# A change to a kernel

A Trainium2 kernel in raw Bass. Each change is traced through the code before it is run; then its result is given, and at the end why.

## The inputs

From the reference program:

~~~python
D_MODEL = 2048
BATCH = 1
SEQ = 256
DEPTH = 1
NSA_HEADS = 16
NSA_GROUPS = 4
NSA_HEADS_PER_GROUP = NSA_HEADS // NSA_GROUPS
NSA_HEAD_DIM = 64
NSA_ROPE_DIM = NSA_HEAD_DIM // 4
CMP_BLOCK = 32
CMP_STRIDE = 16
CMP_HIDDEN = 256
SEL_BLOCK = 64
SEL_TOPK = 16
WINDOW = 512
N_NSA_BRANCHES = 3
MLA_HEADS = 16
MLA_Q_RANK = 512
MLA_KV_RANK = 256
MLA_NOPE_DIM = 64
MLA_ROPE_DIM = 32
MLA_V_DIM = 64
PEER_HEADS = 8
PEER_N_KEYS = 128
PEER_N_EXPERTS = PEER_N_KEYS * PEER_N_KEYS
PEER_QUERY_DIM = 256
PEER_TOPK = 16
PEER_TOKEN_BLOCK = 128
N_BRANCHES = 2
ROPE_THETA = 500000.0
NORM_EPS = 1e-6
Q_BLOCK = 128
SEL_Q_BLOCK = 32
NEG_INF = -1e30
FORCE_BONUS = 1e4
IN_SIZES = (NSA_HEADS * NSA_HEAD_DIM,
            N_NSA_BRANCHES * 2 * NSA_GROUPS * NSA_HEAD_DIM,
            N_NSA_BRANCHES * NSA_HEADS,
            MLA_Q_RANK,
            MLA_KV_RANK,
            MLA_ROPE_DIM,
            N_BRANCHES * D_MODEL)
IN_COLS = sum(IN_SIZES)
~~~

The reference program's inputs, by name, type and shape:

~~~text
x: float32 [1, 256, 2048]
c: float32 [1, 2048]
positions: int32 [1, 256]
ada_w: float32 [1, 2048, 12288]
ada_b: float32 [1, 12288]
attn_pre_g: float32 [1, 2048]
attn_post_g: float32 [1, 2048]
w_in: float32 [1, 2048, 7504]
cmp_pe: float32 [1, 2, 32, 64]
cmp_w1: float32 [1, 2, 2048, 256]
cmp_b1: float32 [1, 2, 256]
cmp_w2: float32 [1, 2, 256, 64]
mla_q_norm_g: float32 [1, 512]
mla_w_q_up: float32 [1, 512, 1536]
mla_kv_norm_g: float32 [1, 256]
mla_w_kv_up: float32 [1, 256, 2048]
w_branch_nsa: float32 [1, 1024, 2048]
w_branch_mla: float32 [1, 1024, 2048]
w_out: float32 [1, 2048, 2048]
ffn_pre_g: float32 [1, 2048]
ffn_post_g: float32 [1, 2048]
peer_w_q: float32 [1, 2048, 2048]
peer_sub_keys: float32 [1, 8, 2, 128, 128]
peer_u: float32 [1, 16384, 2048]
peer_v: float32 [1, 16384, 2048]
~~~

## The kernel

This version passes the check below. Parts that the changes do not touch are left out, as marked.

~~~python
from contextlib import ExitStack
import numpy as np
import concourse.bass as bass
from concourse import mybir
ALU = mybir.AluOpType
ACT = mybir.ActivationFunctionType
AX_X = mybir.AxisListType.X
F32 = mybir.dt.float32
F32R = mybir.dt.float32r
I32 = mybir.dt.int32
U32 = mybir.dt.uint32
P = 128
D = 2048
SEQ = 256
NT = SEQ // P
KD = D // P
NC = 512
HEADS, GROUPS, HD = 16, 4, 64
# ... lines 19 to 31 left out
GM0 = KR0 + MROPE
EPS = 1e-6
NEG = -1e30
# ... lines 35 to 44 stand in the diff
NSEG = 6
TWO_PI = 2.0 * np.pi
PI_PARTS = (6.28125, 0.0019340515136718750, 1.2556659146e-06)
# ... lines 48 to 51 left out
        self.eng, self.sem, self.n = eng, sem, 0
# ... lines 53 to 58 left out
    def link(self, ins):
        self.did(ins)
        self.wait()
def build(nc, x, c, positions, ada_w, ada_b, attn_pre_g, attn_post_g, w_in, cmp_pe, cmp_w1, cmp_b1, cmp_w2,
          mla_q_norm_g, mla_w_q_up, mla_kv_norm_g, mla_w_kv_up, w_branch_nsa, w_branch_mla, w_out,
          ffn_pre_g, ffn_post_g, peer_w_q, peer_sub_keys, peer_u, peer_v, out):
    mod_dram = nc.dram_tensor("mod_rows", [4, D], F32).ap()
# ... lines 66 to 74 left out
    v_tab = peer_v.rearrange("l e d -> (l e) d")
    with ExitStack() as ctx:
        def sem(name):
            return ctx.enter_context(nc.semaphore(name))
        KW = 256
        AR, WR, PR, GR, ER, FR, ACCR, IR, SR, TR = 16, 32, 27, 32, 32, 32, 8, 8, 6, 4
# ... lines 81 to 83 left out
        o_a = 0
        o_g = o_a + AR * KW
        o_e = o_g + GR * KW
        o_c = o_e + ER * KW
        o_f = o_c + ACCR * KW
        o_p = o_f + FR * KW
        o_i = o_p + PR * KW
        o_w = o_i + IR * KW
        o_s = o_w + WR * KW
        o_t = o_s + SR * KW
        def at(off, *dims):
            n = int(np.prod(dims))
            v = arena[:, off:off + n]
            names = ["a", "b", "c", "d", "e"][:len(dims)]
            if len(dims) > 1:
                v = v.rearrange("p (" + " ".join(names) + ") -> p " + " ".join(names), **dict(zip(names, dims)))
            return v
        def split_at(name, off, *dims, dt=F32R):
            return nc.alloc_sbuf_tensor_at(name, [P, *dims], dt, offset=arena_at + 4 * off)
        hT = at(o_a, KD, SEQ)
        wring = at(o_w, WSLOTS, 2, NC)
        w1ring = at(o_w, WSLOTS, 4, CH)
        proj = at(o_p, NT, GM0)
        gates = at(o_g, NT, 2, D)
        x_tok = at(o_g, NT, D)
        X0 = at(o_g + 16 * KW, NT, D)
        ada_ring = at(o_e, ADA_SLOTS, D)
        mod_const = at(o_f, 3, KD)
        mod_cols = at(o_f + KW, 2, KD)
        acc = at(o_c, D)
# ... lines 114 to 116 left out
        partial = [at(o_f + 2 * KW + i * NT * (GM0 - G0), NT, GM0 - G0) for i in range(4)]
        kdup = at(o_f, 2, NT, GROUPS, 2, HD)
        k2dup = at(o_f + 8 * KW, 2, NT, GROUPS, 2, HD)
        KT2 = at(o_f + 16 * KW, 2, GROUPS, SEQ)
        cmpX = at(o_f + 24 * KW, 2, CB // 2, GROUPS * NCMP)
        ropeT = at(o_g + 2 * KW, 4, NT, HEADS, 8)
        cmpHrep = at(o_g + 6 * KW, 2, GROUPS, 4, 32)
        cmpH = at(o_g + 10 * KW, 2, GROUPS * NCMP)
        cmpB = at(o_g + 26 * KW, CH)
        cmpN = at(o_g + 27 * KW, CH)
        qg_row = at(o_g + 11 * KW, MQ)
        kvg_row = at(o_g + 13 * KW, MKV)
        csc = at(o_g + 14 * KW, NT * HEADS, NCMP)
        Pc = at(o_g + 18 * KW, NT, HEADS, 32)
        w2k = at(o_g + 22 * KW, 2, 2, HD)
        w2v = at(o_g + 23 * KW, 2, HD)
        lat_junk = at(o_g + 24 * KW, MQ)
        krst = at(o_g + 31 * KW, NT, MD)
        qT = at(o_e + 16 * KW, NT, PAIRS, P)
        kT = at(o_e + 24 * KW, 2, GROUPS, SEQ)
        v_keep = at(o_f + 16 * KW, NT, 2, GROUPS * HD)
        qm = at(o_f + 20 * KW, NT, HEADS * MD)
        kvm = at(o_p, NT, HEADS * 2 * MN)
        mT = at(o_p + 16 * KW, 2, 3 * P)
        kz = at(o_f + 8 * KW, 2, GROUPS, 2, P)
        vz = at(o_f + 20 * KW, 2, GROUPS, 3 * HD)
        vcz = at(o_f + 26 * KW, GROUPS, 2, P)
        kcz = at(o_f + 30 * KW, GROUPS, 2, 16)
        s_prob = [at(o_s, 2, 2 * P), at(o_s, 2, 4 * P)]
        probT = [at(o_s + 2 * KW, 2, 2 * P), at(o_f + 20 * KW, 2, 4 * P)]
        vc = at(o_s + 4 * KW, GROUPS, HD)
        PcT = at(o_t, NT, GROUPS, P)
        oT = [at(o_f, 2 * PAIRS, P), at(o_f + 8 * KW, 2 * PAIRS, P)]
        wide = at(o_w, WSLOTS, 2 * NC)
        wide2 = at(o_p, W2SLOTS, 2 * NC)
        merged = [at(o_a, D), at(o_e + 24 * KW, D)]
        mergedT = [at(o_a + 8 * KW, KD, P), at(o_f + 16 * KW, KD, P)]
        y, h2T = merged, mergedT
        X = [at(o_g, D), at(o_g + 16 * KW, D)]
        h2 = [at(o_g + 8 * KW, D), at(o_g + 24 * KW, D)]
        gate_a_row = [at(o_c, D), at(o_f + 24 * KW, D)]
        scale_f_row, shift_f_row = at(o_e, D), at(o_e + 8 * KW, D)
        ys = at(o_f + 8 * KW, D)
# ... lines 160 to 162 left out
        shift_k = at(o_f + 20 * KW, 4, P)
        diag_r = at(o_f + 22 * KW, P)
        sk_raw = at(o_i, 2 * PH, P)
        skT = at(o_p + 19 * KW, 2 * PH, NK)
        ada_late = at(o_p + 19 * KW, D)
        scores = [at(o_i, PH, 2 * NK), at(o_e + 24 * KW, PH, 2 * NK)]
        sst = at(o_s + 5 * KW, 2, NK)
        cand = at(o_s + 5 * KW, TOPK, TOPK)
        stmp = at(o_t, 2 * NK)
        onehot = at(o_t, 2, TOPK, TOPK)
# ... lines 173 to 182 stand in the diff
        i12_all = [at(o_e + 18 * KW + 2 * P, 2, PH * TOPK), at(o_e + 20 * KW + 2 * P, 2, PH * TOPK)]
        hot1 = [at(o_s + 2 * KW * i, 4, NK) for i in range(2)]
        hot2 = [[at(o_t + 2 * KW, 4, NK), at(o_e + 22 * KW, 4, NK)], [at(o_t + 2 * KW, 4, NK), at(o_t, 4, NK)]]
# ... lines 186 to 188 left out
        ident = sb("ident", [P, P])
        ones = sb("ones", [P, P])
        causal = sb("causal", [P, 2 * P])
# ... lines 192 to 205 left out
        cstat = sb("cstat", [P, 4, NT * HEADS])
        sums, stat = cstat[:, 0, 0:12].rearrange("p (a b) -> p a b", a=3), cstat[:, 1, 0:8]
# ... lines 208 to 212 left out
        ysq = sb("ysq", [P, NT, D // NC])
        mod_rows_sb = sb("mod_rows_sb", [P, 2, NC])
        mod_bias, mod_gain = mod_rows_sb[:, 0, :], mod_rows_sb[:, 1, :]
# ... lines 216 to 223 stand in the diff
        topi = sb("topi", [P, 3, TOPK], U32)
        topf = sb("topf", [P, 2, TOPK])
        ab_u = sb("ab_u", [P, 2, TOPK], U32)
# ... lines 227 to 234 left out
        PS = ctx.enter_context(nc.psum_tensor("PS", [P, 8, 512], F32))
# ... lines 236 to 242 left out
        w_landed = [sem(f"w_landed{i}") for i in range(WSLOTS)]
        w_used = sem("w_used")
# ... lines 245 to 268 left out
        rows_set, modrow_in = sem("rows_set"), sem("modrow_in")
# ... lines 270 to 279 left out
        norm_in = sem("norm_in")
        sk_in, sk_tr, sk_out = sem("sk_in"), sem("sk_tr"), sem("sk_out")
# ... lines 282 to 288 stand in the diff
                                                          sem("diag_ready"))
        stat_in, stat_out = sem("stat_in"), sem("stat_out")
        hot_ready, hot_scaled, a_in, a_out = sem("hot_ready"), sem("hot_scaled"), sem("a_in"), sem("a_out")
# ... lines 292 to 294 left out
        QTRS = D // NC
# ... lines 296 to 314 left out
        W_BR = W_G5 + 2 * 8
        GATES = (0, 6, 1, 2, 3, 4, 5, 7)
        MIX = 3 * 4 * 8
        def w2_landed(i):
            return 16 * (len(range(i % W2SLOTS, W_BR + MIX, WSLOTS)) + i // W2SLOTS + 1)
# ... lines 320 to 323 left out
        Q_AT = ((73, 82, MIX, MIX + 2), (82, 88, MIX, MIX + 2))
        SC_AT = ((74, 85, MIX + 1, MIX + 3), (85, 91, MIX + 1, MIX + 3))
        QUERIES, NARROW = 64, 16
        LAST_OUT = 4
        NSA_UNITS = PAIRS * 2
        UNITS = NSA_UNITS + PAIRS
        OUTS = GROUPS + PAIRS
        SLOTS = PH * TOPK
# ... lines 332 to 339 left out
        def mix_slot(i):
            if i < 64:
                return MIX1 + i // 2
            return H2_SLOT + 1 + (i - 64) // 2 if i < MIX else H2_SLOT + 17 + i - MIX
# ... lines 344 to 355 stand in the diff
            c0, n = q % 2 * 2 * NC, STEPS[q][1] * P
            return acc[:, c0:c0 + 2 * n]
# ... lines 358 to 370 left out
        def _(sp):
            for t in range(NT):
                sp.dma_start(X0[:, t, :], x_v[:, t, :]).then_inc(x_in, 16)
            def load(m, src, cols=NC):
                if m >= WSLOTS:
                    sp.wait_ge(w_used, m - WSLOTS + 1)
                sp.dma_start(wring[:, m % WSLOTS, :, 0:cols], src).then_inc(w_landed[m % WSLOTS], 16)
# ... lines 378 to 380 left out
            for m, (q, kind, k) in enumerate(FIRST):
                sp.wait_ge(ada_used, 1 + m * 4 // 5)
                if kind == TAILS:
                    load(m, win_v[:, k:k + 2, TAIL0:GM0], TAIL)
                else:
                    if m >= WSLOTS:
                        sp.wait_ge(w_used, m - WSLOTS + 1)
                    c0 = (MAIN[0] if kind == WIDE23 else MAIN[2]) * NC
                    sp.dma_start(wide[:, m % WSLOTS, :], win_v[:, k, c0:c0 + 2 * NC]).then_inc(w_landed[m % WSLOTS], 16)
            load_chunk(W_C3, MAIN[3] * NC)
            load_chunk(W_C4, MAIN[4] * NC)
            for k in range(8):
                m = W_CMP + k
                sp.wait_ge(w_used, m - WSLOTS + 1)
                sp.dma_start(w1ring[:, m % WSLOTS, :, :],
                             w1_v[:, k % 2, 4 * (k // 2):4 * (k // 2) + 4, :]).then_inc(w_landed[m % WSLOTS], 16)
# ... lines 397 to 411 left out
            def mod_row(dst, k, landed):
                sp.dma_start(dst, mod_dram[k, :].partition_broadcast(P)).then_inc(landed, 16)
            for i in range(MIX):
                m = W_BR + i
                sp.wait_ge(w_used, m - WSLOTS + 1)
                if QUERIES <= i < QUERIES + NARROW:
                    n, k = (i - QUERIES) // 8, 2 * ((i - QUERIES) % 8)
                    sp.dma_start(wring[:, m % WSLOTS, :, :], wpq_v[:, k:k + 2, n * NC:(n + 1) * NC]).then_inc(
                        w_landed[m % WSLOTS], 16)
                else:
                    sp.dma_start(wide[:, m % WSLOTS, :], mix_src(i)).then_inc(w_landed[m % WSLOTS], 16)
                if i == 7:
                    sp.wait_ge(ada_cols, len(STEPS) + 4)
                    sp.wait_ge(mod_stored, 16)
                    mod_row(gate_a_row[0], 0, row_in[0])
                if i == 15:
                    sp.wait_ge(mod_stored, 16 * 4)
                    sp.dma_start(sk_raw, peer_sub_keys.rearrange("l h s n d -> n (l h s) d")).then_inc(sk_in, 16)
                    mod_row(scale_f_row, 2, scale_in)
                if i == 23:
                    mod_row(shift_f_row, 1, shift_in)
                    sp.wait_ge(weighed, UNITS)
                    sp.dma_start(shift_k[0:4, :, :], mod_dram[1, :].rearrange("(a b d) -> b a d", a=4, b=4)).then_inc(shift_in, 16)
                if i == 39:
                    sp.wait_ge(merged_ready, 4)
                    sp.dma_start(X[0], x_v[:, 0, :]).then_inc(x2_in[0], 16)
            sp.wait_ge(weighed, 2 * UNITS)
            sp.dma_start(mod_rows[0:16, :], mod_dram[0:4, :].rearrange("k (n c) -> (k n) c", n=4)).then_inc(row_in[1], 16)
            for i in range(MIX):
                if i >= W2SLOTS:
                    sp.wait_ge(w2_used, i - W2SLOTS + 1)
                sp.dma_start(wide2[:, i % W2SLOTS, :], mix_src(i)).then_inc(w_landed[i % W2SLOTS], 16)
# ... lines 444 to 458 stand in the diff
            sp.dma_start(out_v[:, 0, :], X[0]).then_inc(out_stored, 16)
            for n, k in enumerate((2, 3, 0, 1)):
                cols = slice(k * NC, (k + 1) * NC)
                sp.wait_ge(out_ready, n + 2)
                sp.dma_start(out_v[:, 1, cols], X[1][:, cols]).then_inc(out_stored, 16)
            sp.wait_ge(out_stored, 16 * (1 + D // NC))
        @block.gpsimd
        def _(pool):
            ch = Chain(pool, pool_done)
            def ada_first(n):
# ... lines 469 to 473 left out
                for seg in range(2):
                    c0 = seg * D + k0 * P
                    pool.dma_start(place[:, :, seg, :], ada_v[:, j:j + rows_, c0:c0 + s * P]).then_inc(
                        ada_in[n % ADA_SLOTS], 16)
            def ada_row(r):
# ... lines 479 to 482 left out
                elif r > ADA_NSA + 2:
# ... lines 484 to 486 left out
                pool.dma_start(ada_place(r), ada_v[:, j, seg * D:(seg + 1) * D]).then_inc(
                    ada_in[ada_slot(r)[0]], 16)
            ada_first(0)
            pool.memset(ident[:, :], 0.0).then_inc(pool_done, 1)
            pool.memset(ones[:, :], 1.0).then_inc(pool_done, 1)
            pool.memset(causal[:, :], 0.0).then_inc(pool_done, 1)
# ... lines 493 to 496 left out
            pool.affine_select(out=ident[:, :], in_=ident[:, :], compare_op=ALU.not_equal, fill=1.0, base=0,
                               pattern=[[-1, P]], channel_multiplier=1).then_inc(consts, 1)
            pool.affine_select(out=causal[:, P:2 * P], in_=causal[:, P:2 * P], compare_op=ALU.is_ge, fill=NEG, base=0,
# ... lines 500 to 559 left out
            v_halves = peer_v.rearrange("l e (h d) -> (l e h) d", h=D // (D - CD))
            def fetch(tab, dst, idx, landed):
                pool.indirect_dma_start(dst, None, tab, bass.IndirectOffsetOnAxis(ap=idx, axis=0)).then_inc(landed, 16)
            def u_row(i):
                t, k = i // ROWS, i % ROWS
                if i % TOPK == 0:
                    pool.wait_ge(idx_ready, i // TOPK + 1)
                if i == 0:
                    pool.wait_ge(merged_ready, 4)
                elif i == 1:
                    pool.wait_ge(y_mul, 4)
                elif i == 4:
                    pool.wait_ge(x1_ready[0], 1)
                elif i < 5:
                    pool.wait_ge(h2_ready[0], 1)
                elif i < RING:
                    pool.wait_ge(w_used, W_BR + MIX)
# ... lines 577 to 604 stand in the diff
            with nc.allow_non_contiguous_dma("a few hundred words"):
                act.dma_start(ccol[:, :], c.rearrange("o (p j) -> (o p) j", p=P)).then_inc(c_in, 16)
            with nc.allow_non_contiguous_dma("a few hundred words"):
                act.dma_start(pos_i[:, :], positions.rearrange("o (t p) -> p (o t)", p=P)).then_inc(small_in, 16)
            act.dma_start(cmp_rows[0:32, :], cmp_pe.rearrange("l s (i e) d -> (l s i) (e d)", e=2)).then_inc(small_in, 16)
            act.dma_start(cmp_rows[32:32 + 2 * KD, :], ada_b[0, 0:2 * D].rearrange("(k n) -> k n", n=P)).then_inc(small_in, 16)
# ... lines 611 to 618 left out
            act.wait_ge(rows_set, 4)
            for t in range(NT):
                ins = nc.scalar.activation(x_tok[:, t, :], X0[:, t, :], ACT.Square, scale=float(D) ** -0.5,
# ... lines 622 to 627 left out
            for t in range(NT):
                nc.scalar.activation(x_tok[:, t, :], X0[:, t, :], ACT.Copy, scale=rstd[:, t:t + 1]).then_inc(xn_ready, 1)
# ... lines 630 to 636 left out
            def chunk_out(n, used, dst, out_sem, bank=None):
                act.wait_ge(w_used, used)
# ... lines 639 to 645 left out
            def gate_chunk_out(c_):
                act.wait_ge(w_used, gate_tile(c_) + 8)
# ... lines 648 to 653 left out
            def part_copy(q, kind):
                act.wait_ge(w_used, first_done(q, kind))
# ... lines 656 to 675 left out
            act.wait_ge(rows_set, 2)
            for k in range(4):
                act.dma_start(mod_bias[k:P:32, :],
                              ada_b[0, (2 + k) * D:(3 + k) * D].rearrange("(k n) -> k n", k=4)).then_inc(modrow_in, 16)
# ... lines 680 to 712 left out
            nc.scalar.activation(csc, csc, ACT.Exp, scale=NSA_SCALE).then_inc(cexp_ready, 1)
# ... lines 714 to 722 left out
            def softmax_exp(t, n):
                r, K = n % 2, (t + 1) * P
                act.wait_ge(nmax_ready, t * UNITS + n + 1)
                for hh in range(2):
                    part = s_prob[t][:, r, hh * K:(hh + 1) * K]
                    ins = nc.scalar.activation(part, part, ACT.Exp, bias=nmax[:, r, hh:hh + 1],
                                               scale=NSA_SCALE if n < NSA_UNITS else MLA_SCALE,
# ... lines 730 to 788 left out
            def used(t, i):
                act.wait_ge(w2_used if t else w_used, i if t else W_BR + i)
# ... lines 791 to 802 left out
            def y_square(t, n):
# ... lines 804 to 809 left out
                nc.scalar.activation(sq_y, PS[:, 4 + n, :], ACT.Square, scale=float(D) ** -0.5,
                                     accum_out=sums[:, 0, n:n + 1]).then_inc(y_sq, 1)
            def gated_square(n):
                act.wait_ge(y_mul, n + 1)
                act.wait_ge(y_sq, n + 1)
                nc.scalar.activation(sq_y, y[0][:, n * NC:(n + 1) * NC], ACT.Square, scale=float(D) ** -0.5,
# ... lines 816 to 834 left out
            def fetch(src):
                nc.scalar.copy(sst.rearrange("p s n -> p (s n)"), src).then_inc(sst_ready, 1)
# ... lines 837 to 845 left out
            act.wait_ge(rows_set, 4)
# ... lines 847 to 859 left out
            def dots_activated(b):
                cols = slice(b % 4 * BATCH, b % 4 * BATCH + BATCH)
                act.wait_ge(u_free, (b + 1) * BATCH)
                if b >= 4:
                    act.wait_ge(coef_ready, b - 3)
                nc.scalar.activation(act_g[:, cols], dots[:, cols], ACT.Gelu_apprx_tanh).then_inc(gelu_ready, 1)
            for n in range(4):
                if n == 2:
                    act.wait_ge(idx_ready, 1)
                    act.wait_ge(sc_out, 1)
                    fetch(scores[0][:, 1, :])
# ... lines 871 to 873 left out
                if n == 0:
                    act.wait_ge(sc_out, 1)
# ... lines 876 to 881 stand in the diff
                        softmax_exp(1, n)
                    if s == unit_slot(n) + 5 and (n >= NSA_UNITS or n % 4 == 3):
# ... lines 884 to 895 left out
            def second_projections(s):
# ... lines 897 to 912 left out
                if s == NORM + 3:
                    act.wait_ge(x1_ready[1], 1)
                    nc.scalar.activation(h2[1], X[1], ACT.Square, scale=float(D) ** -0.5,
# ... lines 916 to 921 left out
            for s in range(SLOTS):
                u, b = s // TOPK, s // BATCH
                if s == 12:
                    act.wait_ge(sc_out, 4)
                if s % TOPK == 12 and u < PH - 2:
                    act.wait_ge(idx_ready, u + 2)
                    fetch(scores[0][:, u + 2, :])
                if s == SLOTS - TOPK:
                    act.wait_ge(idx_ready, PH)
                    act.wait_ge(sc_out, 5)
                    fetch(scores[1][:, 0, :])
                if s < MIX1:
                    second_attention(s)
                second_projections(s)
                if s % TOPK == GEXP_AT:
# ... lines 937 to 942 stand in the diff
            def stat_turned(t):
                act.wait_ge(stat_in, t + 1)
                nc.scalar.copy(statT[t].rearrange("p a k -> p (a k)"), PS[:, 0 if t == 0 else 4, 0:3 * P]).then_inc(stat_out, 1)
            def hot_times(m):
                t = m // 32
                act.wait_ge(hot_ready, m + 1)
                for k in range(2, 4):
                    part, tok = hot2[t][m % 2][:, k, :], 4 * (m % 32) + k
                    ins = nc.scalar.activation(part, part, ACT.Copy, scale=statT[t][:, 0, tok:tok + 1])
                ins.then_inc(hot_scaled, 1)
            def a_kept(m):
                t, m4 = m // 32, 4 * (m % 32)
# ... lines 955 to 964 stand in the diff
                        act.wait_ge(v_free, ROWS * (t + 1))
                    elif k < 2:
                        act.wait_ge(y_ready, 2 * t + k + 1)
                    if t:
                        act.wait_ge(sq_done, 4)
                    nc.scalar.activation(sq_junk[k], PS[:, 4 * t + k, :], ACT.Square, scale=float(D) ** -0.5,
                                         accum_out=ysq[:, t, k:k + 1]).then_inc(sq_done, 1)
            for r in range(PH):
                for b in range(TOPK // BATCH):
                    nb = (PH + r) * 4 + b
                    dots_activated(nb - 1)
                    if b == 1 and r + 2 < PH:
                        act.wait_ge(idx_ready, r + PH + 2)
                        fetch(scores[1][:, r + 2, :])
                    if b == 1 and r + 1 < PH:
# ... lines 980 to 996 stand in the diff
                if m > 32:
                    a_kept(m - 1)
            a_kept(63)
# ... lines 1000 to 1005 left out
        def _(pe):
            def tile_ready(m):
                pe.wait_ge(w_landed[m % WSLOTS], 16 * (m // WSLOTS + 1))
            def products(bank, m, w, k, lhs, ktiles, cols=NC):
                kk = 2 * w + k
                for t in range(NT):
                    ins = nc.tensor.matmul(PS[:, bank + t, 0:cols], lhs[:, kk, t * P:(t + 1) * P],
                                           wring[:, m % WSLOTS, k, 0:cols], start=(kk == 0), stop=(kk == ktiles - 1))
                return ins
            def chunk(bank, m, lhs, ktiles, cols=NC, part=None):
                for w in part or range(ktiles // 2):
# ... lines 1017 to 1019 left out
                    ins.then_inc(w_used, 1)
            def column_sums(k):
# ... lines 1022 to 1024 left out
                for n in range(4):
                    ins = nc.tensor.matmul(PS[32 * n:32 * n + 32, MOD_BANK[k], :], ones[:, 0:32], acc[:, n * NC:(n + 1) * NC],
# ... lines 1027 to 1030 left out
            for n, (q, t) in enumerate(TURNS):
                pe.wait_ge(xn_ready, t + 1)
                for k in range(4):
                    ins = nc.tensor.transpose(PS[:, n, k * P:(k + 1) * P], x_tok[:, t, (4 * q + k) * P:(4 * q + k + 1) * P],
                                              ident[:, :])
# ... lines 1036 to 1039 left out
            nc.tensor.transpose(PS[:, 7, 0:rows_n], cmp_rows[:, :], ident[0:rows_n, 0:rows_n]).then_inc(tr_done, 1)
            def modulation_sums(q):
# ... lines 1042 to 1045 left out
                for k in range(2 * s):
                    c0 = 2 * kq + k
                    ins = nc.tensor.matmul(PS[:, 6, c0:c0 + 1], first_acc(q)[:, k * P:(k + 1) * P], ones[:, 0:1],
# ... lines 1049 to 1051 left out
            for q, (kq, s) in enumerate(STEPS):
                for m, (_, kind, k0) in enumerate(FIRST):
# ... lines 1054 to 1063 left out
                    for t in range(NT):
                        for i in range(2):
# ... lines 1066 to 1068 left out
                            ins = nc.tensor.matmul(PS[:, bank + t, 0:cols], hT[:, kk, t * P:(t + 1) * P],
                                                   wring[:, m % WSLOTS, i, 0:cols], start=(kk == k1), stop=(kk == k2 - 1))
                        if t == 1:
                            ins.then_inc(w_used, 1)
                        elif ahead and s == 2:
# ... lines 1074 to 1090 left out
            for j4 in range(4):
                for s in range(2):
                    tile_ready(W_CMP + 2 * j4 + s)
                for kk in range(4):
                    j = 4 * j4 + kk
                    for s in range(2):
# ... lines 1097 to 1099 left out
                        if kk == 3:
                            ins.then_inc(w_used, 1)
# ... lines 1102 to 1176 left out
            def gate_products(c_, w, k):
# ... lines 1178 to 1181 left out
                if k == 1:
                    ins.then_inc(w_used, 1)
# ... lines 1184 to 1376 left out
            def tile_of(t, i):
# ... lines 1378 to 1380 left out
                pe.wait_ge(w_landed[i % W2SLOTS], w2_landed(i))
                return wide2[:, i % W2SLOTS, :]
            def mix(t, i):
# ... lines 1384 to 1391 left out
                if t == 0 and QUERIES <= i < QUERIES + NARROW:
# ... lines 1393 to 1398 left out
                    for j in range(2):
                        ins = nc.tensor.matmul(PS[:, 4 + n, :], h2T[0][:, 2 * w + j, :], wring[:, (W_BR + i) % WSLOTS, j, :],
                                               start=(w + j == 0), stop=(2 * w + j == 15))
                    ins.then_inc(w_used, 1)
# ... lines 1403 to 1416 left out
                used = w2_used if t else w_used
# ... lines 1418 to 1434 left out
            def shift_first(g):
                nc.tensor.matmul(PS[:, 4 + g, :].rearrange("p (a b) -> p a b", b=P), shift_k[0:4, g, :],
                                 ident[0:4, 0:4].unsqueeze(2).to_broadcast([4, 4, P]), start=True, stop=False)
# ... lines 1438 to 1443 left out
            def turn_h2(g):
                for k in range(4):
                    ins = nc.tensor.transpose(PS[:, 4 + g, k * P:(k + 1) * P],
                                              h2[1][:, (4 * g + k) * P:(4 * g + k + 1) * P], ident[:, :])
# ... lines 1448 to 1461 left out
            for i in range(64, MIX + 4):
                mix(0, i)
            def second_attention(s):
# ... lines 1465 to 1472 left out
                for p in range(PAIRS):
                    for hh in range(2):
# ... lines 1475 to 1480 stand in the diff
                if s < MIX1:
                    second_attention(s)
                if s == MIX1:
                    pe.wait_ge(o_out, 2 * OUTS)
                for i in range(MIX + 4):
# ... lines 1486 to 1494 left out
                    ffn_row(1)
                if s == H2_SLOT:
# ... lines 1497 to 1502 stand in the diff
                    pe.wait_ge(u_free, ROWS)
                srcs = (coef_all[t], i12_all[t][:, 0, :], i12_all[t][:, 1, :])
                for k, src in enumerate(srcs):
                    ins = nc.tensor.transpose(PS[:, 4 * t, k * P:(k + 1) * P], src, ident[:, :])
                ins.then_inc(stat_in, 1)
            def a_rows(m):
                t = m // 32
                pe.wait_ge(hot_scaled, m + 1)
                if m % 32 >= 2:
                    pe.wait_ge(a_out, m - 1)
                for k in range(4):
# ... lines 1514 to 1532 stand in the diff
                if n == len(BLOCKS) - 1:
                    ins.then_inc(y_ready, 1)
                elif tiles != (0,) or j < NK - 1:
                    ins.then_inc(d_used, 1)
            pe.wait_ge(q_nat, 8)
# ... lines 1538 to 1557 stand in the diff
            for n in range(NB, len(BLOCKS)):
                block_products(n)
        @block.vector
        def _(dve):
# ... lines 1562 to 1564 left out
            v.memset(mod_gain, 1.0).then_inc(rows_set, 1)
            v.memset(mod_bias, 0.0).then_inc(rows_set, 1)
            v.memset(rstd[:, 0:1], 0.0).then_inc(rows_set, 1)
# ... lines 1568 to 1573 left out
            v.memset(eps[:, :], EPS).then_inc(rows_set, 1)
# ... lines 1575 to 1627 left out
            for k in range(16):
                f = float(np.float32(500000.0) ** np.float32(-k * (2.0 / MROPE)))
# ... lines 1630 to 1720 left out
            for s in range(2):
                rows60 = slice(64 * s, 64 * s + GROUPS * NCMP)
                dve.wait_ge(w_used, W_CMP + 7 + s)
# ... lines 1724 to 1845 left out
            def used(t, i):
                dve.wait_ge(w2_used if t else w_used, i if t else W_BR + i)
# ... lines 1848 to 1911 left out
            v.tensor_scalar(diag_r, ident[:, :], stat[:, 7:8], None, ALU.mult).then_inc(diag_made, 1)
# ... lines 1913 to 1940 left out
            def topk_parts(u):
                def halves(s):
# ... lines 1943 to 1945 left out
                    top16(s, sst[:, s, :], stmp[:, 0:NK])
# ... lines 1947 to 1952 left out
                def experts():
# ... lines 1954 to 1960 left out
                    link(v.tensor_tensor(onehot, onehot, topf[:, :, :].unsqueeze(2).to_broadcast([P, 2, TOPK, TOPK]),
                                         ALU.mult))
# ... lines 1963 to 1970 stand in the diff
                    link(v.tensor_scalar(gate[u % 2][:, :], gate_e[:, :], gate_s[:, 2:3], None, ALU.mult))
                return [lambda: halves(0), lambda: halves(1), candidates, experts, gates_]
            def coefs(nb):
                u, cols = nb // 4, slice(nb % 4 * BATCH, nb % 4 * BATCH + BATCH)
                all_cols = slice(nb % (4 * PH) * BATCH, nb % (4 * PH) * BATCH + BATCH)
                dve.wait_ge(gelu_ready, nb + 1)
                v.tensor_tensor(coef_all[u // PH][:, all_cols], act_g[:, cols], gate[u % 2][:, cols],
                                ALU.mult).then_inc(coef_ready, 1)
# ... lines 1979 to 1991 left out
            def finish_second():
                far = PS[:, 6:8, :].rearrange("p a b -> p (a b)")
                dve.wait_ge(sq_done, 6)
                ch.did(v.tensor_tensor(far, far, gate_f_row[:, CD:], ALU.mult))
# ... lines 1996 to 2043 left out
            def dot(i):
                t, e = i // ROWS, i % TOPK
                dve.wait_ge(u_in[i % RING], 16 * (i // RING + 1))
                row = Urow[i % RING]
                v.tensor_tensor_reduce(row, row, h2[t], 1.0, 0.0, ALU.mult, ALU.add, dots[:, e:e + 1]).then_inc(u_free, 1)
            for s in range(SLOTS):
# ... lines 2050 to 2057 left out
                at_ = TOPK_AT if u + 1 < PH else LATE_AT
                if e % BATCH == BATCH - 1 and s >= 2 * BATCH:
                    coefs(s // BATCH - 2)
                if e in at_:
                    parts[at_.index(e)]()
            coefs(4 * PH - 2)
            def hots(m):
                t, tok = m // 32, 4 * (m % 32)
                if m >= 2:
                    dve.wait_ge(a_in, m - 1)
                keys = iota_k.unsqueeze(1)
                v.tensor_tensor(hot1[m % 2], keys.to_broadcast([P, 4, NK]),
                                statT[t][:, 1, tok:tok + 4].unsqueeze(2).to_broadcast([P, 4, NK]), ALU.is_equal)
                for k in range(2):
                    v.tensor_scalar(hot2[t][m % 2][:, k, :], iota_k, statT[t][:, 2, tok + k:tok + k + 1],
                                    statT[t][:, 0, tok + k:tok + k + 1], ALU.is_equal, ALU.mult)
# ... lines 2074 to 2092 stand in the diff
            parts = topk_parts(PH + 1)
            for part in parts[0:2]:
                part()
            for r in range(PH):
                u = PH + r
                later = topk_parts(u + 2) if r + 2 < PH else []
                for b in range(TOPK // BATCH):
                    nb = 4 * u + b
                    dot(nb * BATCH)
# ... lines 2102 to 2109 stand in the diff
                        parts[2]()
                        parts[3]()
                    if b == 2 and parts:
# ... lines 2113 to 2115 left out
                        later[1]()
                    if nb == 4 * PH:
# ... lines 2118 to 2136 stand in the diff
_INS = ["x", "c", "positions", "ada_w", "ada_b", "attn_pre_g", "attn_post_g", "w_in", "cmp_pe", "cmp_w1", "cmp_b1",
        "cmp_w2", "mla_q_norm_g", "mla_w_q_up", "mla_kv_norm_g", "mla_w_kv_up", "w_branch_nsa", "w_branch_mla", "w_out",
        "ffn_pre_g", "ffn_post_g", "peer_w_q", "peer_sub_keys", "peer_u", "peer_v"]
def kernel(**inputs):
# ... lines 2141 to 2150 left out
    out = nc.dram_tensor("out_0_dram", (1, SEQ, D), _mybir.dt.float32, kind="ExternalOutput").ap()
# ... lines 2152 to 2154 left out
~~~

## The check

Each version is built for the chip and then run in the instruction-level simulator with its race detector on. The run must end, and the outputs must be finite and agree with the reference within bounds. A version can fail by a data race, a semaphore race, a deadlock, NaN or inf, wrong values, a read of memory that it has not written, or a refusal by the build. The simulator fills memory that was never written with NaN and refuses most reads of bytes that still belong to an earlier tile.

## Change 1, to the kernel above

~~~diff
--- before.py
+++ after.py
@@ -35,10 +35,10 @@
 NSA_SCALE = HD ** -0.5
 MLA_SCALE = MD ** -0.5
 PH, NK, TOPK = 8, 128, 16
-RING = 8
+RING = 7
 BATCH = 4
 CD = 1024
-V0RING, VRING, DRING = 4, 4, 6
+DRING = 6
 WSLOTS = 8
 W2SLOTS = 4
 ADA_SLOTS = 4
@@ -173,10 +173,12 @@
         A_T = [at(o_f + 16 * KW, NK, P), at(o_g + 24 * KW, NK, P)]
         gate_f_row = at(o_f + 16 * KW, D)
         y_gate = at(o_f + 24 * KW, CD)
-        Urow = [at(o, D) for o in (o_f, o_c, o_e, o_e + 8 * KW, o_a, o_a + 8 * KW, o_w + 13 * KW, o_w + 21 * KW)]
-        Vrow0 = [at(o, D - CD) for o in (o_g + 8 * KW, o_g + 12 * KW, o_f + 8 * KW, o_f + 12 * KW)]
-        Vrow = [at(o, D - CD) for o in (o_a + 8 * KW, o_a + 12 * KW, o_w + 21 * KW, o_w + 25 * KW)]
+        Urow = [at(o, D) for o in (o_f, o_c, o_e, o_e + 8 * KW, o_a, o_a + 8 * KW, o_w + 13 * KW)]
+        v_ring_b = [o_w, o_w + 4 * KW, o_w + 8 * KW, o_w + 21 * KW, o_w + 25 * KW]
+        v_ring_c = [o_g + 8 * KW, o_g + 12 * KW, o_f + 8 * KW, o_f + 12 * KW, o_w + 21 * KW, o_w + 25 * KW]
+        v_ring_d = [o_a + 8 * KW, o_a + 12 * KW, o_w + 21 * KW, o_w + 25 * KW]
         Vblk = [at(o, CD) for o in (o_g + 8 * KW, o_g + 12 * KW, o_a, o_a + 4 * KW, o_w + 13 * KW, o_w + 17 * KW)]
+        Vblk_early = [at(o, CD) for o in (o_f + 8 * KW, o_f + 12 * KW, o_w + 21 * KW, o_w + 25 * KW)]
         diag = [at(o_e + 16 * KW + P * i, P) for i in range(4)]
         coef_all = [at(o_e + 18 * KW, PH * TOPK), at(o_e + 20 * KW, PH * TOPK)]
         idx_all = [at(o_e + 18 * KW + P, PH * TOPK).bitcast(U32), at(o_e + 20 * KW + P, PH * TOPK).bitcast(U32)]
@@ -216,8 +218,8 @@
         mtmp = mod_rows_sb
         statT = [mod_rows_sb[:, 0, 0:3 * P].rearrange("p (a k) -> p a k", a=3),
                  mod_rows_sb[:, 1, 0:3 * P].rearrange("p (a k) -> p a k", a=3)]
-        idx_v = [causal[:, 0:P].bitcast(U32), mod_rows_sb[:, 0, 3 * P:4 * P].bitcast(U32)]
-        coef_v = [cstat[:, :, :].rearrange("p a b -> p (a b)"), mod_rows_sb[:, 1, 3 * P:4 * P]]
+        idx_v = [ones[:, :].bitcast(U32), mod_rows_sb[:, 0, 3 * P:4 * P].bitcast(U32)]
+        coef_v = mod_rows_sb[:, 1, 3 * P:4 * P]
         iota_k = causal[:, P:2 * P]
         qry, qryT = mod_rows_sb[:, 0, :], mod_rows_sb[:, 1, :].rearrange("p (k t) -> p k t", t=P)
         top = sb("top", [P, 3, TOPK])
@@ -282,7 +284,8 @@
         sst_ready, top_ready, gexp_ready, idx_ready = (sem("sst_ready"), sem("top_ready"), sem("gexp_ready"),
                                                        sem("idx_ready"))
         u_in = [sem(f"u_in{i}") for i in range(RING)]
-        v_in = [sem(f"v_in{i}") for i in range(V0RING)]
+        v_in = [sem(f"v_in{i}") for i in range(6)]
+        early_in = [w_landed[6], w_landed[7], sem("early_in2"), sem("early_in3")]
         u_free = sem("u_free")
         v_free, d_used = sem("v_free"), sem("d_used")
         gelu_ready, coef_ready, diag_ready = (sem("gelu_ready"), sem("coef_ready"),
@@ -344,12 +347,39 @@
         TOPK_AT, LATE_AT, GEXP_AT = (0, 1, 2, 4, 9), (2, 3, 4, 6, 10), 6
         DOTS_AT = {6: (6, 7, 8, 9), 7: (), 8: (10,), 9: (11,), 10: (12,), 11: (), 12: (13,), 13: ()}
         ROWS = PH * TOPK
-        V0_ROWS = ROWS // 2
-        NB = 24
+        V_B, V_C = ROWS // 2, 48
+        V_PLACE = ([(v_ring_b[n % 5], (0, 1, 2, 4, 5)[n % 5]) for n in range(V_B)] +
+                   [(v_ring_c[n % 6], n % 6) for n in range(V_C)] + [(v_ring_c[n % 2], n % 2) for n in range(ROWS - V_B - V_C)] +
+                   [(v_ring_d[n % 4], n % 4) for n in range(ROWS)])
+        Vrow = [at(o, D - CD) for o, k in V_PLACE]
+        def v_sem(n):
+            return v_in[V_PLACE[n][1]]
+        def v_landed(n):
+            return 16 * len([m for m in range(n + 1) if V_PLACE[m][1] == V_PLACE[n][1]])
+        def v_before(n):
+            return max([m for m in range(n) if V_PLACE[m][0] == V_PLACE[n][0] or V_PLACE[m][1] == V_PLACE[n][1]], default=-1) + 1
+        def v_slot(n):
+            return 14 + 3 * n // 2 if n < 32 else 62 + 2 * (n - 32)
+        def v_step(n):
+            return (n - V_B) // 3 + 3 if n < V_B + V_C else 19 + n - V_B - V_C
+        def v_issue(n):
+            if n < V_B:
+                return v_slot(n) + 1
+            k = n - V_B
+            return ROWS + RING + 4 + (4 * k // 3 if k < V_C else 64 + 4 * (k - V_C))
+        EARLY, BESIDE = 32, 24
+        NB = EARLY + BESIDE
         BLOCKS = [(j, (0,)) for j in range(NB)] + [(j, (0, 1)) for j in range(NB, NK)] + [(j, (1,)) for j in range(NB)]
+        def block_sem(n):
+            return early_in[n % 4] if n < EARLY else w_landed[(n - EARLY) % DRING]
         def block_landed(n):
-            return 16 * (len(range(n % DRING, W_BR + MIX, WSLOTS)) + len(range(n % DRING, MIX, W2SLOTS)) * (n % DRING < W2SLOTS) +
-                         n // DRING + 1)
+            if n < EARLY:
+                return 16 * (len(range(6 + n % 4, W_BR + MIX, WSLOTS)) * (n % 4 < 2) + n // 4 + 1)
+            d = n - EARLY
+            return 16 * (len(range(d % DRING, W_BR + MIX, WSLOTS)) + len(range(d % DRING, MIX, W2SLOTS)) * (d % DRING < W2SLOTS) +
+                         d // DRING + 1)
+        def block_place(n):
+            return Vblk_early[n % 4] if n < EARLY else Vblk[(n - EARLY) % DRING]
         ROW0 = 2 * KD
         RMS_X, RMS_LAT, RMS_Y, RMS_X1, RMS_F = 0, 2, 6, 8, 10
         def first_acc(q):
@@ -444,15 +474,18 @@
                 if i == 39:
                     sp.wait_ge(merged_ready, 8)
                     sp.dma_start(X[1], x_v[:, 1, :]).then_inc(x2_in[1], 16)
-            sp.wait_ge(u_free, 2 * ROWS - 24)
             for n, (j, tiles) in enumerate(BLOCKS):
-                if n < 2:
-                    sp.wait_ge(v_free, V0_ROWS)
-                elif n < DRING:
+                if n < 4:
+                    sp.wait_ge(v_free, V_B + V_C - 4 + n + 1)
+                elif n < EARLY:
+                    sp.wait_ge(d_used, n - 3)
+                elif n < EARLY + 2:
+                    sp.wait_ge(v_free, ROWS)
+                elif n < EARLY + DRING:
                     sp.wait_ge(u_free, 2 * ROWS)
                 else:
                     sp.wait_ge(d_used, n - DRING + 1)
-                sp.dma_start(Vblk[n % DRING], v_tab[j * P:(j + 1) * P, 0:CD]).then_inc(w_landed[n % DRING], 16)
+                sp.dma_start(block_place(n), v_tab[j * P:(j + 1) * P, 0:CD]).then_inc(block_sem(n), 16)
                 if n == 64:
                     mod_row(gate_f_row, 3, row_in[0])
             sp.wait_ge(out_ready, 1)
@@ -577,28 +610,27 @@
                 else:
                     pool.wait_ge(u_free, i - RING + 1)
                 fetch(u_tab, Urow[i % RING], idx_all[t][:, k:k + 1], u_in[i % RING])
-            def v0_row(n):
+            def v_row(n):
                 if n == 0:
+                    pool.wait_ge(w_used, W_BR + MIX)
+                elif n == V_B:
+                    pool.wait_ge(u_free, ROWS)
+                elif n == ROWS:
+                    pool.wait_ge(u_free, 2 * ROWS)
                     pool.wait_ge(rows_set, 5)
-                    pool.wait_ge(u_free, ROWS)
-                if n >= V0RING:
-                    pool.wait_ge(v_free, n - V0RING + 1)
-                fetch(v_halves, Vrow0[n % V0RING], idx_v[0][:, n:n + 1], v_in[n % V0RING])
-            def v_row(n):
-                t, k = (0, V0_ROWS + n) if n < ROWS - V0_ROWS else (1, n - (ROWS - V0_ROWS))
-                if n == 0:
-                    pool.wait_ge(u_free, 2 * ROWS)
-                pool.wait_ge(v_free, V0_ROWS + n - VRING + 1)
-                if t and k == 0:
-                    pool.wait_ge(rows_set, 6)
-                fetch(v_halves, Vrow[n % VRING], idx_v[t][:, k:k + 1], v_in[n % VRING])
+                    pool.wait_ge(v_free, ROWS)
+                elif n == ROWS + 2:
+                    pool.wait_ge(d_used, EARLY)
+                if v_before(n):
+                    pool.wait_ge(v_free, v_before(n))
+                fetch(v_halves, Vrow[n], idx_v[n // ROWS][:, n % ROWS:n % ROWS + 1], v_sem(n))
+            n = 0
             for i in range(2 * ROWS):
                 u_row(i)
-                if i >= ROWS + RING + 4 and i % 2 == 0:
-                    v0_row((i - ROWS - RING - 4) // 2)
-            for n in range((ROWS - RING - 4) // 2, V0_ROWS):
-                v0_row(n)
-            for n in range(2 * ROWS - V0_ROWS):
+                while n < ROWS and v_issue(n) <= i:
+                    v_row(n)
+                    n += 1
+            for n in range(n, 2 * ROWS):
                 v_row(n)
         @block.scalar
         def _(act):
@@ -876,6 +908,11 @@
                     fetch(scores[0][:, 0, :])
                 if n == 1:
                     gate_exp(0)
+            def v_diag(n):
+                act.wait_ge(coef_ready, n // BATCH + 1)
+                if n >= 4:
+                    act.wait_ge(v_free, n - 3)
+                nc.scalar.activation(diag[n % 4], ident[:, :], ACT.Copy, scale=coef_all[0][:, n:n + 1]).then_inc(diag_ready, 1)
             def second_attention(s):
                 for n in range(UNITS):
                     if s == unit_slot(n) + 2:
@@ -937,6 +974,9 @@
                     gate_exp(u + 1)
                 if s % BATCH == BATCH - 1 and b:
                     dots_activated(b - 1)
+                for n in range(V_B):
+                    if v_slot(n) == s + 1:
+                        v_diag(n)
             act.wait_ge(sc_out, 8)
             act.wait_ge(idx_ready, PH + 1)
             fetch(scores[1][:, 1, :])
@@ -955,10 +995,6 @@
                 act.wait_ge(a_in, m + 1)
                 nc.scalar.copy(A_T[t].rearrange("p i t -> p t i")[:, m4:m4 + 4, :],
                                PS[:, 4 * t + m % 2, :].rearrange("p (t i) -> p t i", t=4)).then_inc(a_out, 1)
-            def v0_diag(n):
-                if n >= 4:
-                    act.wait_ge(v_free, n - 3)
-                nc.scalar.activation(diag[n % 4], ident[:, :], ACT.Copy, scale=coef_all[0][:, n:n + 1]).then_inc(diag_ready, 1)
             def e_squares(t, banks):
                 for k in banks:
                     if k == 2:
@@ -980,17 +1016,19 @@
                         gate_exp(r + PH + 1)
                     if nb == PH * 4:
                         stat_turned(0)
-                    if nb > PH * 4:
-                        hot_times(nb - PH * 4 - 1)
-                        a_kept(nb - PH * 4 - 1)
-                    for n in range(2 * (nb - PH * 4 - 2), 2 * (nb - PH * 4 - 1)):
-                        if n >= 0:
-                            v0_diag(n)
+                    m = nb - PH * 4
+                    if 0 < m <= 16:
+                        hot_times(2 * m - 2)
+                        hot_times(2 * m - 1)
+                        a_kept(2 * m - 2)
+                        a_kept(2 * m - 1)
+                    for n in range(V_B, ROWS):
+                        if v_step(n) == m + 1:
+                            v_diag(n)
             dots_activated(2 * PH * 4 - 1)
-            hot_times(31)
-            a_kept(31)
-            for n in range(2 * 30, V0_ROWS):
-                v0_diag(n)
+            for n in range(V_B, ROWS):
+                if v_step(n) > 32:
+                    v_diag(n)
             stat_turned(1)
             for m in range(32, 64):
                 hot_times(m)
@@ -1475,6 +1513,13 @@
                         if s == head_slot(p, hh):
                             pe.wait_ge(mt_out, PAIRS + 2 * p + hh)
                             turn_head(1, p, hh).then_inc(mt_in, 1)
+            def v_row(n):
+                pe.wait_ge(v_sem(n), v_landed(n))
+                pe.wait_ge(diag_ready, n + 1)
+                for k in range(2):
+                    ins = nc.tensor.matmul(PS[:, 2 + k, :], diag[n % 4], Vrow[n][:, k * NC:(k + 1) * NC],
+                                           start=(n == 0), stop=(n == ROWS - 1), skip_group_check=True)
+                ins.then_inc(v_free, 1)
             pe.wait_ge(q_nat, 4)
             pe.wait_ge(sc_out, 4)
             for s in range(SLOTS):
@@ -1497,6 +1542,9 @@
                     pe.wait_ge(h2_ready[1], 1)
                     for g in range(4):
                         turn_h2(g)
+                for n in range(V_B):
+                    if v_slot(n) == s:
+                        v_row(n)
             def turn_stats(t):
                 pe.wait_ge(coef_ready, 4 * PH * (t + 1))
                 if t == 0:
@@ -1514,19 +1562,12 @@
                     ins = nc.tensor.matmul(PS[:, 4 * t + m % 2, k * P:(k + 1) * P], hot2[t][m % 2][:, k, :],
                                            hot1[m % 2][:, k, :], start=True, stop=True)
                 ins.then_inc(a_in, 1)
-            def v0_row(n):
-                pe.wait_ge(v_in[n % V0RING], 16 * (n // V0RING + 1))
-                pe.wait_ge(diag_ready, n + 1)
-                for k in range(2):
-                    ins = nc.tensor.matmul(PS[:, 2 + k, :], diag[n % 4], Vrow0[n % V0RING][:, k * NC:(k + 1) * NC],
-                                           start=(n == 0), stop=(n == V0_ROWS - 1), skip_group_check=True)
-                ins.then_inc(v_free, 1)
             def block_products(n):
                 j, tiles = BLOCKS[n]
-                pe.wait_ge(w_landed[n % DRING], block_landed(n))
+                pe.wait_ge(block_sem(n), block_landed(n))
                 for t in tiles:
                     for k in range(2):
-                        ins = nc.tensor.matmul(PS[:, 4 * t + k, :], A_T[t][:, j, :], Vblk[n % DRING][:, k * NC:(k + 1) * NC],
+                        ins = nc.tensor.matmul(PS[:, 4 * t + k, :], A_T[t][:, j, :], block_place(n)[:, k * NC:(k + 1) * NC],
                                                start=(j == NB * t), stop=(j == (NB - 1 if t else NK - 1)), skip_group_check=True)
                         if j == (NB - 1 if t else NK - 1) and (t == 0 or k == 0):
                             ins.then_inc(y_ready, 1)
@@ -1538,20 +1579,27 @@
             pe.wait_ge(sc_out, 8)
             turn_stats(0)
             for m in range(32):
-                if m:
-                    a_rows(m - 1)
-                for n in range(2 * (m - 3), 2 * (m - 2)):
-                    if n >= 0:
-                        v0_row(n)
-            a_rows(31)
-            for n in range(2 * 29, V0_ROWS):
-                v0_row(n)
+                if 0 < m <= 16:
+                    a_rows(2 * m - 2)
+                    a_rows(2 * m - 1)
+                for n in range(V_B, ROWS):
+                    if v_step(n) == m:
+                        v_row(n)
+                if m == 17:
+                    pe.wait_ge(a_out, 32)
+                if m >= 17:
+                    block_products(2 * (m - 17))
+                    block_products(2 * (m - 17) + 1)
+            for n in range(V_B, ROWS):
+                if v_step(n) >= 32:
+                    v_row(n)
+            block_products(30)
+            block_products(31)
             turn_stats(1)
-            pe.wait_ge(a_out, 32)
-            n = 0
+            n = EARLY
             for m in range(32, 64):
                 a_rows(m)
-                if (m - 31) * NB // 32 > n:
+                if EARLY + (m - 31) * BESIDE // 32 > n:
                     block_products(n)
                     n += 1
             pe.wait_ge(a_out, 64)
@@ -1963,8 +2011,13 @@
                     t, cols = u // PH, slice(u % PH * TOPK, (u % PH + 1) * TOPK)
                     i12 = i12_all[t][:, :, cols]
                     link(v.tensor_reduce(i12, onehot, AX_X, ALU.add))
-                    v.scalar_tensor_tensor(out=idx_all[t][:, cols], in0=i12[:, 0, :], scalar=float(NK), in1=i12[:, 1, :],
-                                           op0=ALU.mult, op1=ALU.add).then_inc(idx_ready, 1)
+                    ins = v.scalar_tensor_tensor(out=idx_all[t][:, cols], in0=i12[:, 0, :], scalar=float(NK), in1=i12[:, 1, :],
+                                                 op0=ALU.mult, op1=ALU.add)
+                    if t == 0:
+                        link(ins)
+                        ins = v.tensor_scalar(idx_v[0][:, cols], idx_all[0][:, cols], float(D // (D - CD)), float(CD // (D - CD)),
+                                              ALU.mult, ALU.add)
+                    ins.then_inc(idx_ready, 1)
                 def gates_():
                     dve.wait_ge(gexp_ready, u + 1)
                     link(v.reciprocal(gate_s[:, 2:3], gate_s[:, 1:2]))
@@ -2074,19 +2127,19 @@
                 v.tensor_tensor(hot2[t][m % 2][:, 2:4, :], keys.to_broadcast([P, 2, NK]),
                                 statT[t][:, 2, tok + 2:tok + 4].unsqueeze(2).to_broadcast([P, 2, NK]),
                                 ALU.is_equal).then_inc(hot_ready, 1)
-            def v_ready(t):
-                v.tensor_copy(coef_v[t], coef_all[t])
-                v.tensor_scalar(idx_v[t], idx_all[t], float(D // (D - CD)), float(CD // (D - CD)), ALU.mult,
+            def v_ready():
+                v.tensor_copy(coef_v, coef_all[1])
+                v.tensor_scalar(idx_v[1], idx_all[1], float(D // (D - CD)), float(CD // (D - CD)), ALU.mult,
                                 ALU.add).then_inc(rows_set, 1)
             def v_added(n):
-                t, k = (0, V0_ROWS + n) if n < ROWS - V0_ROWS else (1, n - (ROWS - V0_ROWS))
-                dve.wait_ge(v_in[n % VRING], 16 * (len(range(n % VRING, V0_ROWS, V0RING)) + n // VRING + 1))
-                sums_t = PS[:, 4 * t + 2:4 * t + 4, :].rearrange("p a b -> p (a b)")
-                dve.wait_ge(v_free, V0_ROWS + n)
-                if t and k == 0:
-                    ins = v.tensor_scalar(sums_t, Vrow[n % VRING], coef_v[t][:, k:k + 1], None, ALU.mult)
+                k = n - ROWS
+                dve.wait_ge(v_sem(n), v_landed(n))
+                sums_t = PS[:, 6:8, :].rearrange("p a b -> p (a b)")
+                dve.wait_ge(v_free, n)
+                if k == 0:
+                    ins = v.tensor_scalar(sums_t, Vrow[n], coef_v[:, k:k + 1], None, ALU.mult)
                 else:
-                    ins = v.scalar_tensor_tensor(out=sums_t, in0=Vrow[n % VRING], scalar=coef_v[t][:, k:k + 1], in1=sums_t,
+                    ins = v.scalar_tensor_tensor(out=sums_t, in0=Vrow[n], scalar=coef_v[:, k:k + 1], in1=sums_t,
                                                  op0=ALU.mult, op1=ALU.add)
                 ins.then_inc(v_free, 1)
             link(v.tensor_copy(iota_k, iota_i[:, :]))
@@ -2102,8 +2155,6 @@
                     dot(nb * BATCH + 1)
                     if nb == 4 * PH:
                         coefs(nb - 1)
-                        dve.wait_ge(coef_ready, 4 * PH)
-                        v_ready(0)
                     dot(nb * BATCH + 2)
                     dot(nb * BATCH + 3)
                     if b == 0 and parts:
@@ -2118,19 +2169,21 @@
                         dve.wait_ge(stat_out, 1)
                     else:
                         coefs(nb - 1)
-                    hots(nb - 4 * PH)
+                    if nb < 4 * PH + 16:
+                        hots(2 * (nb - 4 * PH))
+                        hots(2 * (nb - 4 * PH) + 1)
                 parts = later
             coefs(8 * PH - 1)
             dve.wait_ge(coef_ready, 8 * PH)
-            v_ready(1)
+            v_ready()
             dve.wait_ge(stat_out, 2)
-            n = 0
+            n = ROWS
             for m in range(32, 64):
                 hots(m)
                 if m % 2:
                     v_added(n)
                     n += 1
-            for n in range(n, 2 * ROWS - V0_ROWS):
+            for n in range(n, 2 * ROWS):
                 v_added(n)
             finish_first()
             finish_second()
~~~

### Trace

1. The diff in order.
 - Constants: RING 8→7; V0RING and VRING go, DRING=6 stays.
 - Places: Urow loses o_w+21KW; v_ring_b/c/d and Vblk_early (o_f+8, o_f+12, o_w+21, o_w+25 KW) are new.
 - idx_v[0] moves from causal to ones; coef_v keeps tile 1 only.
 - Semaphores: v_in grows to 6; early_in = w_landed[6], w_landed[7] and two new ones.
 - Schedule: V_B=64, V_C=48, V_PLACE, v_slot, v_step, v_issue; EARLY=32, BESIDE=24, NB=56; block_sem, block_landed, block_place.
 - SP: new waits before the block loads. Pool: one v_row for all 256 rows.
 - ACT: v_diag inside the slots and in the later steps; hot_times and a_kept run two per step.
 - PE: v_row (banks 2, 3) inside the slots; 32 early blocks (banks 0, 1) inside the m loop.
 - DVE: idx_v[0] written in experts(); v_ready and v_added serve tile 1 only; hots run two per step.

2. Where do the new rings lie? KW is 256 words, so a V row of 1024 words is 4 KW and A_T (16384 words) is 64 KW. A_T[0] runs from o_f+16KW over 16 KW of o_f, all 27 of o_p, 8 of o_i and 13 of o_w, ending at o_w+13KW. v_ring_b uses o_w+0..12KW, which lies inside A_T[0]. Is a row there still unread when A_T[0] is written? Rows 0..63 are consumed on PE in the slots (v_slot(63)=124), before `a_rows(0)`; ACT's a_kept waits `a_in`, which a_rows raises later on PE, where the Trainium skill states that matmuls complete in program order. Ordered.

3. A_T[1] runs from o_g+24KW over o_e and o_c to o_f+16KW, so it covers Vblk_early[0..1] and diag. It is written by a_kept(32) onward, after `a_rows(32)`, which stands after `block_products(31)`. That program order closes it.

4. Index columns: `idx_v[0][:, cols]` is written after `link(ins)`, and `idx_ready` is raised on that last instruction. Pool row 0 goes out at i=15, having waited `idx_ready` 1; row 63 at i=125, unit 3 against unit 7 waited. Written first. The values, idx*2+1, are below 2^24. The last readers of `ones` are partly in lines left out; the printed readers are the modulation sums, long before.

5. Slot phase, order of waits. Row 0: PE s=14; diag made by ACT at s=13 on `coef_ready` 1, which DVE raises at s=11 (`coefs(s // BATCH - 2)`); pool issues it at i=15 after `u_free` 9, that is dot(8). Row 32: slot 62, pool i=63 needs u_free 57. Row 63: slot 124, pool i=125 needs u_free 119. DVE need not be ahead of PE in any of these on the printed lines. What banks 2 and 3 hold in the slots is in lines left out.

6. Ring reuse. Row 5 waits v_free 1 (row 0 has the same place and semaphore). Row 64: sem 0 last used by row 60, so v_free 61, plus u_free 128 for h2[0]'s place. Row 68: o_w+21KW, last row 63, v_free 64. Row 112 waits for row 106, v_free 107. `v_before` also covers the same semaphore, so two DMAs of one v_in are never open together. diag[n%4]: `act.wait_ge(v_free, n - 3)` covers row n-4.

7. Later phase, a middle step m=8. DVE hots(16), hots(17) wait a_in 15 and 16, given by PE's a_rows(14), (15) at m=8. Those wait hot_scaled 16, given by ACT at m=8, whose dots_activated needs u_free 160, and DVE has 164 by then. Rows of step 8 are 79..81; pool i for k=17 is 139+22=161, needing u_free 155. No cycle here.

8. Early blocks: does each load's wait fall before its consumer on PE? SP: `if n < 4: sp.wait_ge(v_free, V_B + V_C - 4 + n + 1)` gives 109, 110, 111, 112 for blocks 0..3. These free the places of rows 108..111 (k=44..47, k%6 = 2, 3, 4, 5), so the places match.
 PE order in iteration m: first `if v_step(n) == m: v_row(n)`, then, from m=17, `block_products(2 * (m - 17))` and the next one.
 v_step(n) = (n-64)//3+3. Row 106: 42//3+3=17. Row 107: 43//3=14, 17. Row 108: 44//3=14, 17. Row 109: 45//3=15, so 18.

9. At m=17 PE therefore finishes rows up to 108 and v_free stands at 109. Block 0: SP's wait for 109 is met, it loads, and PE proceeds. Block 1, still in m=17: PE waits `block_sem(1)` = w_landed[7] for 16*(len(range(7, W_BR+MIX, 8)) + 0 + 1), one more increment than the ring loads with m%8=7 gave. That increment comes only from SP's load of block 1, and SP waits v_free 110 before it.

10. Can anything else raise v_free to 110? Row 109's increment is on PE, at m=18, behind block_products(1). DVE's v_added raises v_free, but first waits `dve.wait_ge(v_free, n)` with n≥128. No other printed line raises it. Could w_landed[7] have surplus increments? The wide2 loads touch w_landed[0..3] only, and later blocks use w_landed[0..5] behind block 1 on SP. So PE waits for SP and SP waits for PE, with no timing involved.

11. The remaining places. Blocks 4..31 wait d_used n-3, the previous user of the slot. Blocks 32, 33 wait v_free 128; block 38 waits d_used 33. Row 130 waits d_used 32 for o_w+21KW. `rows_set` 5 is now raised by the sole v_ready. Start flags j==56*t and the stop flags match BLOCKS. gate_f_row at n=64 comes after d_used 59, past A_T[0]'s j 0..15. These hold, but the later ones are never reached.

12. Weighing: the cycle of steps 8 to 10 is certain on every schedule. The unseen uses of ones and of banks 2 and 3 are only possible faults. The forecast is a hang with PE at block_products(1) and SP at the v_free 110 wait.

Verdict before the run: it deadlocks (chance of passing: 3 in 100).

### Result

The version deadlocked.

~~~text
DeadlockException: Deadlock detected!
simulate(): machine quiescent with 26 timeline(s) still parked — deadlock:
  core 0 I-12693: parked on SemWait { wait: SyncWait { sync_type: semaphore, id: 243, ant_name: Some("gelu_ready"), wait_mode: sem_ge_imm, wait_value: Some(52), wait_reg: None }, receive_overhead_ns: 7 }
  core 0 I-2750: parked on SemWait { wait: SyncWait { sync_type: semaphore, id: 241, ant_name: Some("v_free"), wait_mode: sem_ge_imm, wait_value: Some(113), wait_reg: None }, receive_overhead_ns: 8 }
  core 0 I-5056: parked on SemWait { wait: SyncWait { sync_type: semaphore, id: 241, ant_name: Some("v_free"), wait_mode: sem_ge_imm, wait_value: Some(110), wait_reg: None }, receive_overhead_ns: 8 }
[cut]
~~~

## Trying a fix

Steps 8 to 10 found it: v_free 110 needs row 109, which PE issues at m=18, behind block 1 at m=17. The parked v_free 113 fits Pool's row 114, and gelu_ready 52 is DVE's coefs(51). PE must issue row 109 first, so its blocks start at 18.

~~~diff
--- before.py
+++ after.py
@@ -1588,12 +1588,12 @@
                 if m == 17:
                     pe.wait_ge(a_out, 32)
-                if m >= 17:
-                    block_products(2 * (m - 17))
-                    block_products(2 * (m - 17) + 1)
+                if m >= 18:
+                    block_products(2 * (m - 18))
+                    block_products(2 * (m - 18) + 1)
             for n in range(V_B, ROWS):
                 if v_step(n) >= 32:
                     v_row(n)
-            block_products(30)
-            block_products(31)
+            for n in range(28, EARLY):
+                block_products(n)
             turn_stats(1)
             n = EARLY
~~~

Rows 109 to 111 now precede block 0 on PE, so the waits for 109 to 112 can all be met. The loop gives blocks 0 to 27 and the tail 28 to 31, all before turn_stats(1), which keeps A_T[1] off their places. Pool, ACT and DVE waits for rows 112 to 127 point to earlier steps. Left-out uses of ones or of banks 2 and 3 could still give wrong values. Chance of passing: 77 in 100.

The patched version passed the check.

The pass bears out that block 1 must not stand before row 109 on PE, and shows that no fault hidden behind the deadlock fails the check; the patched version was not run on a chip. The patch cures the cycle. Starting at `m >= 18` gives up little of the change: block 0 moves behind rows 109 to 111 and four blocks instead of two follow the loop. Giving row 109 an earlier `v_step` would be another place to mend (not run).

## Why change 1 failed

The deciding rule comes from the code: an engine cannot pass a wait that depends, here through SP, on an increment later in its own stream. Before the change SP's first loads waited for `V0_ROWS`, and PE issued every `v0_row` before its first `block_products`, so each `v_free` increment that SP's first loads needed stood ahead of the blocks. A chip would hang too (not run).

The trace in hindsight. The forecast was right. Steps 8 to 10 decided it, by setting each load's threshold against the rows PE has finished at that call.

Step 10 is false in "later blocks use w_landed[0..5]": that holds from block 32 on. Early blocks 5, 9 and so on up to 29 also raise `w_landed[7]`, though behind block 1 on SP, so the conclusion stands. Step 1 is loose in placing all 32 early blocks inside the m loop: in the failing version blocks 0 to 29 run there, and 30 and 31 stand after it.

Step 4 left earlier readers of `ones`, and step 5 the contents of banks 2 and 3, to left-out lines. The patched version keeps both arrangements, so the doubts did not fail the check.

To carry over. When an engine waits for a load whose own wait counts that engine's increments, compute the semaphore value reached at each consuming call, with whatever other engines can add by then, and compare it with that load's threshold, block by block.
